# A change to a kernel

A Trainium2 kernel in raw Bass. Each change is traced through the code before it is run; then its result is given, and at the end why.

## The inputs

From the reference program:

~~~python
D_MODEL = 1024
BATCH = 1
SEQ = 256
DEPTH = 1
DEC_BATCH = 1
DEC_SEQ = 1024
PAST_LEN = 128
SSD_D_INNER = 1024
SSD_HEAD_DIM = 64
SSD_N_HEADS = SSD_D_INNER // SSD_HEAD_DIM
SSD_N_GROUPS = 2
SSD_D_STATE = 64
SSD_CONV = 5
SSD_CHUNK = 128
SSD_CONV_DIM = SSD_D_INNER + 2 * SSD_N_GROUPS * SSD_D_STATE
ATTN_HEADS = 8
ATTN_HEAD_DIM = 64
ATTN_V_DIM = 2 * ATTN_HEAD_DIM
ATTN_QK_WIDTH = ATTN_HEADS * 2 * ATTN_HEAD_DIM
ATTN_V_WIDTH = ATTN_HEADS * ATTN_V_DIM
Q_BLOCK = 128
REL_BUCKETS = 32
REL_MAX_DIST = 128
PEER_N_KEYS = 128
PEER_N_EXPERTS = PEER_N_KEYS * PEER_N_KEYS
PEER_HEADS = 8
PEER_D_KEY = 128
PEER_TOPK = 16
PEER_TOKEN_BLOCK = 128
IN_WIDTH = SSD_D_INNER + SSD_CONV_DIM + 2 * SSD_N_HEADS + 2 * ATTN_QK_WIDTH + ATTN_V_WIDTH + 2 * D_MODEL
EPS = 1e-6
kernel_name = "hybrid_ssd_diffattn_peer_encoder"
~~~

The reference program's inputs, by name, type and shape:

~~~text
x_prompt: float32 [1, 256, 1024]
x_sample: float32 [1, 1024, 1024]
rel_bias: float32 [32, 8]
norm1_gain: float32 [1, 1024]
w_in: float32 [1, 1024, 7456]
conv_w: float32 [1, 5, 1, 1280]
conv_b: float32 [1, 1280]
dt_bias_f: float32 [1, 16]
dt_bias_b: float32 [1, 16]
a_log_f: float32 [1, 16]
a_log_b: float32 [1, 16]
d_skip: float32 [1, 16]
ssd_norm_gain: float32 [1, 1024]
w_ssd_proj: float32 [1, 1024, 1024]
q_norm_gain: float32 [1, 64]
k_norm_gain: float32 [1, 64]
lambda_q1: float32 [1, 64]
lambda_k1: float32 [1, 64]
lambda_q2: float32 [1, 64]
lambda_k2: float32 [1, 64]
subln_gain: float32 [1, 128]
w_attn_proj: float32 [1, 1024, 1024]
w_out: float32 [1, 1024, 1024]
norm2_gain: float32 [1, 1024]
peer_w_q: float32 [1, 1024, 1024]
peer_sub_keys: float32 [1, 2, 128, 64]
peer_u: float32 [1, 16384, 1024]
peer_v: float32 [1, 16384, 1024]
~~~

## The kernel

This version passes the check below. Parts that the changes do not touch are left out, as marked.

~~~python
import math
from contextlib import ExitStack
import concourse.bass as bass
from concourse import mybir
F32 = mybir.dt.float32
U32 = mybir.dt.uint32
ALU = mybir.AluOpType
ACT = mybir.ActivationFunctionType
AX = mybir.AxisListType
P = 128
D = 1024
DC = D // P
# ... lines 13 to 18 left out
SSD_HEADS, SSD_HD, STATE = 16, 64, 64
# ... lines 20 to 24 left out
KEYS, TOPK, PHEADS = 128, 16, 8
# ... lines 26 to 29 left out
DB = TD // P
# ... lines 31 to 38 left out
        ins.then_inc(self.sem, 1)
        self.n += 1
    def settle(self):
        self.eng.wait_ge(self.sem, self.n)
    def link(self, ins):
        self.step(ins)
        self.settle()
class Consts:
    def __init__(self, nc):
        self.nc, self.own = nc, []
    def semaphore(self, name):
        self.own.append(self.nc.alloc_semaphore(name=name))
        return self.own[-1]
    def software_semaphore(self, name):
        return self.nc.alloc_semaphore(name=name)
    def end_stage(self):
        self.nc.clear_and_free_semaphores(self.own)
        self.nc.all_engine_barrier()
        self.own = []
def constants(nc, ctx):
    c = Consts(nc)
    c.ident = ctx.enter_context(nc.sbuf_tensor("ident", [P, P], F32))
    c.ones = ctx.enter_context(nc.sbuf_tensor("ones", [P, P], F32))
    c.exchange = ctx.enter_context(nc.sbuf_tensor("exchange", [P, P], F32))
    filled = ctx.enter_context(nc.semaphore("c_filled"))
    shaped = ctx.enter_context(nc.semaphore("c_shaped"))
    with nc.Block() as block:
        @block.gpsimd
        def _(pool):
            pool.memset(c.ones[:], 1.0).then_inc(filled, 1)
            pool.wait_ge(filled, 1)
            pool.affine_select(out=c.ident[:], in_=c.ones[:], compare_op=ALU.is_equal, fill=0.0, base=0,
                               pattern=[[-1, P]], channel_multiplier=1).then_inc(shaped, 1)
            pool.affine_select(out=c.exchange[:], in_=c.ones[:], compare_op=ALU.is_equal, fill=0.0, base=1 - P,
# ... lines 73 to 78 stand in the diff
        sem = c.semaphore
        FR = mybir.dt.float32r
        PASSES = ((0, 0), (0, 1), (1, 0))
        opening = sb("opening", [P, 2 * (PADW + CONVW)])
        x_in = [opening[:, b * D:(b + 1) * D] for b in range(2)]
        x_nrm = [opening[:, (2 + b) * D:(3 + b) * D] for b in range(2)]
        pad = [opening[:, b * PADW:(b + 1) * PADW] for b in range(2)]
        conv = [opening[:, 2 * PADW + b * CONVW:2 * PADW + (b + 1) * CONVW] for b in range(2)]
        cw, cb = sb("cw", [P, CONV_TILES, CONV]), sb("cb", [P, CONV_TILES])
        g1 = sb("g1", [P, DC])
        ms, rt = sb("ms", [P, 2]), sb("rt", [P, 2])
        xt = [opening[:, 4 * D + q * 512:4 * D + (q + 1) * 512].rearrange("p (a b) -> p a b", a=4) for q in range(2)]
        xn = [sb(f"xn{j}", [P, DC, T], FR) for j in range(2)]
        VD = D + 2 * SSD_HEADS
        VN = VD // 3
        raw = [sb(f"w_raw{b}", [P, VD]) for b in range(2)]
        w = [[sb(f"w_tile{b}{j}", [P, DC, P], FR) for j in range(2)] for b in range(2)]
        wv = [sb(f"wv{j}", [P, DC, VD], FR) for j in range(2)]
        out = [sb(f"proj_out{b}", [P, T]) for b in range(2)]
        x_sq = out[0][:, 0:D]
        turned = [ctx.enter_context(nc.psum_tensor(f"turned{b}", [P, 4, P], F32)) for b in range(2)]
        acc = [ctx.enter_context(nc.psum_tensor(f"proj_acc{b}", [P, 3, 512], F32)) for b in range(2)]
        g1_in = sem("p_g1_in")
        x_loaded = [sem(f"p_x_loaded{b}") for b in range(2)]
        sq_done, rt_done, rc_done = sem("p_sq_done"), sem("p_rt_done"), sem("p_rc_done")
        ms_done, x_scaled, x_turned = sem("p_ms_done"), sem("p_x_scaled"), sem("p_x_turned")
        xt_done, x_hi = sem("p_xt_done"), sem("p_x_hi")
        x_lo = [sem(f"p_x_lo{q}") for q in range(2)]
        raw_in = [sem(f"p_raw_in{b}") for b in range(2)]
        w_hi, w_lo = sem("p_w_hi"), sem("p_w_lo")
        tile_done = [sem(f"p_tile_done{b}") for b in range(2)]
        evacuated = [sem(f"p_evacuated{b}") for b in range(2)]
        stored = [c.software_semaphore(f"p_stored{b}") for b in range(2)]
        conv_in, halo_done = sem("p_conv_in"), sem("p_halo_done")
        conv_step, conv_done, silu_done = sem("p_conv_step"), sem("p_conv_done"), sem("p_silu_done")
        HALF = PROJ_TILES // 2
# ... lines 115 to 117 left out
        accf = [a.rearrange("p a b -> p (a b)") for a in acc]
# ... lines 119 to 132 left out
        with nc.Block() as block:
            @block.sync
            def _(sp):
# ... lines 136 to 160 left out
                sp.dma_start(v32[:], vec32.unsqueeze(0).broadcast_to([P, 2, 32])).then_inc(v32_in, 16)
# ... lines 162 to 169 left out
            def _(act):
# ... lines 171 to 257 left out
                for j in range(VB):
                    act.wait_ge(tile_done[0], V0 + j + 1)
                    act.wait_ge(stored[0], (V0 + j) * 16)
                    nc.scalar.activation(dt_raw[:, 2 * j, :], acc[0][:, 2, step_cols], ACT.Copy)
                    nc.scalar.activation(thirds(out[0]), acc[0][:, :, 0:VN], ACT.Copy).then_inc(evacuated[0], 1)
# ... lines 263 to 276 left out
            def _(dve):
                dve.wait_ge(g1_in, 16)
                def scale_turned(n):
                    for q in range(2):
# ... lines 281 to 283 left out
                        nc.vector.tensor_tensor(xt[q][:], turned[q][:], g1[:, 4 * q:4 * q + 4].unsqueeze(2).broadcast_to([P, 4, P]),
# ... lines 285 to 332 left out
                for j in range(VB):
                    dve.wait_ge(tile_done[1], V0 + j + 1)
                    dve.wait_ge(stored[1], (V0 + j) * 16)
                    nc.vector.tensor_copy(dt_raw[:, 2 * j + 1, :], acc[1][:, 2, step_cols])
                    nc.vector.tensor_copy(thirds(out[1]), acc[1][:, :, 0:VN]).then_inc(evacuated[1], 1)
# ... lines 338 to 342 left out
                dc.link(nc.vector.tensor_tensor(tf[0], dt_raw[:], v32[:, 0:1, :].broadcast_to([P, TB, 32]), ALU.add))
# ... lines 344 to 355 left out
                dc.link(nc.vector.tensor_tensor(a_dt[:], dt[:], acol[:].unsqueeze(1).broadcast_to([P, TB, 32]), ALU.mult))
# ... lines 357 to 360 left out
            def _(pe):
                def tile_part(s, b, half):
# ... lines 363 to 368 left out
                    for k in range(half * HV, (half + 1) * HV):
                        for i, (p, q) in enumerate(PASSES):
                            last = nc.tensor.matmul(acc[b][:, s, 0:tn], w[b][p][:, k, :], xn[q][:, k, t0:t0 + tn],
# ... lines 372 to 375 left out
                for n in range(TB):
# ... lines 377 to 379 left out
                    for q in range(2):
                        if n:
                            pe.wait_ge(xt_done, 2 * n + q - 1)
                        for j in range(4):
                            last = nc.tensor.transpose(turned[q][:, j, :], x_nrm[n % 2][:, (4 * q + j) * P:(4 * q + j + 1) * P], c.ident[:])
# ... lines 385 to 387 left out
                def tile(b):
                    for k in range(DC):
                        for i, (p, q) in enumerate(PASSES):
                            for s, (t0, tn) in enumerate(SPANS):
                                last = nc.tensor.matmul(acc[b][:, s, 0:tn], w[b][p][:, k, :], xn[q][:, k, t0:t0 + tn],
# ... lines 393 to 402 left out
                for tb in range(TB):
                    b = tb % 2
                    pe.wait_ge(evacuated[b], V0 + tb // 2)
                    for k in range(DC):
                        for i, (p, q) in enumerate(PASSES):
                            x_part = xn[p][:, k, tb * P:(tb + 1) * P]
                            st = dict(start=(k == 0 and i == 0), stop=(k == DC - 1 and i == 2))
                            for s in range(3):
                                last = nc.tensor.matmul(acc[b][:, s, 0:VN], x_part, wv[q][:, k, s * VN:(s + 1) * VN], **st)
# ... lines 412 to 470 left out
def ssd(nc, c, feat, dt_steps, d_col, gain, yn_feat, rpart):
    QUADS, C4 = 4, 4 * SSD_HD
# ... lines 473 to 489 left out
    with ExitStack() as ctx:
        sb = lambda n, s, d=F32: ctx.enter_context(nc.sbuf_tensor(n, s, d))
        ps = lambda n, s: ctx.enter_context(nc.psum_tensor(n, s, F32))
# ... lines 493 to 513 left out
        x_tok = [sb(f"x_tok{b}", [P, TB, C4]) for b in range(2)]
        xw = [[sb(f"xw{j}{d}", [P, C4]) for d in range(2)] for j in range(2)]
        after, before, zero = (t[:, 0:P] for t in (xw[0][0], xw[0][1], xw[1][0]))
        neg_f = [t[:, P:2 * P] for t in (xw[0][0], xw[0][1])]
        pick_f = xw[1][0][:, P:P + 2 * TB]
        prev = [sb(f"prev{b}", [P, TB, C4]) for b in range(2)]
        scan_t = sb("scan_t", [P, C4])
# ... lines 521 to 525 left out
        seg = ps("seg", [P, 4, 512])
        turn_bank = [ps(f"turn_bank{b}", [P, 512]) for b in range(2)]
        py = [ps(f"py{b}", [P, 512]) for b in range(2)]
# ... lines 529 to 534 left out
        qk_sums = py[0][0:ROWS, :]
        root, rinv = (e_all[0:ROWS, j].rearrange("p a b -> p (a b)") for j in range(2))
        state_bank = [t[:, 0:C4] for t in turn_bank], turn_bank[1][:, 0:C4]
        first = [seg[:, j, :] for j in range(4)] + [t[:] for t in turn_bank]
        ring = [seg[:, j, :] for j in range(3)]
        plain = seg[:, 3, :]
        place = {ch: i for i, ch in enumerate(TURN_ORDER)}
        norm_bank = [turn_bank[0][:], turn_bank[1][:], plain[:, 0:256]], [seg[:, 0, :], seg[:, 1, :], seg[:, 2, 0:256]]
# ... lines 543 to 564 left out
        with nc.Block() as block:
# ... lines 566 to 603 left out
            def _(pool):
# ... lines 605 to 609 left out
                sel(upto, c.ones, ALU.is_ge, 0.0, 1, -1)
                sel(since, c.ones, ALU.is_ge, 0.0, -1, 1)
                sel(after, c.ones, ALU.is_gt, 0.0, -1, 1)
                sel(before, c.ones, ALU.is_gt, 0.0, 1, -1)
# ... lines 614 to 623 left out
                nc.gpsimd.tensor_copy(ident_r[:], c.ident[:])
                for d in range(2):
                    nc.gpsimd.tensor_copy(pick_both[:, :, 64 * d:64 * d + 64],
                                          pick_f[:, TB * d:TB * d + TB].unsqueeze(2).broadcast_to([P, TB, 64]))
# ... lines 628 to 638 left out
                def weigh(q, k):
# ... lines 640 to 642 left out
                    for d, ch in enumerate(steps[k]):
                        ins = nc.gpsimd.tensor_tensor(
                            xw[k % 2][d].rearrange("p (h e) -> p h e", h=4), x_tok[q % 2][:, place[ch], :].rearrange("p (h e) -> p h e", h=4),
                            wst[:, d, ch, 4 * q:4 * q + 4].unsqueeze(2).broadcast_to([P, 4, 64]), ALU.mult)
# ... lines 647 to 649 left out
                def skip_of(q):
                    if q >= 2:
                        pool.wait_ge(y_done, (q - 1) * TB)
                    for j in range(2):
                        ins = nc.gpsimd.tensor_scalar(skip[q % 2][j][:], c.ident[:], dcol[:, 2 * q + j:2 * q + j + 1], None, ALU.mult)
# ... lines 655 to 670 left out
            def _(act):
                def keep_turned(q, u):
                    act.wait_ge(x_turned, q * UNITS + u + 1)
                    bank = turn_bank[u % 2] if q == 0 else turn_bank[0]
                    nc.scalar.activation(x_tok[q % 2][:, 2 * u:2 * u + 2, :].rearrange("p a b -> p (a b)"), bank[:],
# ... lines 676 to 685 left out
                for k in range(2 * TB):
                    act.wait_ge(pe_a, TB + 6 + k + 1)
                    nc.scalar.activation(cbT[:, k // TB, k % TB, :], py[k % 2][:, 0:P], ACT.Copy).then_inc(act_a, 1)
# ... lines 689 to 702 left out
                nc.scalar.activation(rows[:], seg[:], ACT.Copy).then_inc(row_hi, 1)
                def keep_y(n):
                    q, ch = divmod(n, TB)
                    act.wait_ge(y_done, n + 1)
                    nc.scalar.activation(y_all[:, 2 * q:2 * q + 2, ch * P:(ch + 1) * P],
                                         py[n % 2][:, 0:2 * P].rearrange("p (a b) -> p a b", a=2), ACT.Copy).then_inc(y_read, 1)
# ... lines 709 to 739 left out
                for k in (6, 7):
                    square_y(k)
                root_of(0)
                for j in range(4, 8):
                    square_qk(j)
                root_of(1)
                for j in range(8, 16):
                    square_qk(j)
                act.wait_ge(qk_root_in, 1)
                nc.scalar.activation(root, root, ACT.Sqrt).then_inc(qk_root, 1)
                act.wait_ge(qk_rinv, 1)
                nc.scalar.activation(rpart[0][0:ROWS, :], rinv, ACT.Copy).then_inc(qk_hi, 1)
            @block.tensor
            def _(pe):
                def turn_x(q, u):
                    if q == 0 and u >= 2:
                        pe.wait_ge(x_tok_done, u - 1)
                    if q:
                        pe.wait_ge(x_tok_done, q * UNITS + u)
                    bank = turn_bank[u % 2] if q == 0 else turn_bank[0]
                    for i, ch in enumerate(TURN_ORDER[2 * u:2 * u + 2]):
                        for j in range(2):
                            last = nc.tensor.transpose(bank[:, (2 * i + j) * P:(2 * i + j + 1) * P],
                                                       xT[q % 3][j][:, ch * P:(ch + 1) * P], c.ident[:])
                    last.then_inc(x_turned, 1)
                def states(q, k):
                    g = q // 2
                    pe.wait_ge(xw_done, q * NS + k + 1)
                    if q:
                        pe.wait_ge(scanned, q * NS + k)
                    elif k >= 2:
                        pe.wait_ge(scanned, k - 1)
                    bank = state_bank[1] if q else state_bank[0][k % 2]
                    for d, ch in enumerate(steps[k]):
# ... lines 774 to 779 stand in the diff
                pe.wait_ge(bc_in, 32)
                for ch in range(TB):
                    if ch >= 2:
                        pe.wait_ge(dve_a, ch - 1)
                    nc.tensor.transpose(py[ch % 2][:, 0:P], bT[:, ch * P:(ch + 1) * P], c.ident[:]).then_inc(pe_a, 1)
                pe.wait_ge(masks, 2)
                pe.wait_ge(dve_a, TB)
                pe.wait_ge(steps_in, 16)
                pe.wait_ge(x_tok_done, UNITS)
                for bank, m, d in zip(first, (upto, since, after, before, c.ones, c.ones), (0, 1, 0, 1, 0, 1)):
                    nc.tensor.matmul(bank[:, 0:160], m[:],
                                     a[:, :, 16 * d:16 * d + 16], start=True, stop=True).then_inc(pe_a, 1)
                for k in range(2 * TB):
                    g, ch = k // TB, k % TB
# ... lines 794 to 799 stand in the diff
                        pe.wait_ge(cs_spread, 1)
                        pe.wait_ge(dve_a, TB + 2)
                        pe.wait_ge(act_a, 1)
                    if 1 <= k <= 16:
                        head = k - 1
                        last = nc.tensor.transpose(seg[:, head // 4, head % 4 * P:(head % 4 + 1) * P], cs_set[:, head, :], c.ident[:])
                        if head == 15:
                            last.then_inc(row_sums, 1)
# ... lines 808 to 813 stand in the diff
                    if n:
                        pe.wait_ge(ecs_done, n)
                    nc.tensor.matmul(plain, pick_both[:, ch, :], rows[:, q, :], start=True, stop=True).then_inc(cs_done, 1)
                    for d in range(2):
                        at = 2 * n + d
                        if at >= 3:
                            pe.wait_ge(exp_done, at - 2)
                        one = pick_r[:, d * TB + ch:d * TB + ch + 1]
                        nc.tensor.matmul(ring[at % 3], one.broadcast_to([P, P]), rows[:, q, :], start=True, stop=False)
                        nc.tensor.matmul(ring[at % 3].rearrange("p (a b) -> p a b", a=4), ident_r[:],
                                         neg[d][:].unsqueeze(1).broadcast_to([P, 4, P]), start=False, stop=True).then_inc(masked, 1)
                def outputs(n):
                    q, ch = divmod(n, TB)
                    if ch == 0:
                        pe.wait_ge(scanned, (q + 1) * NS)
                    pe.wait_ge(m_done, n + 1)
                    pe.wait_ge(ce_done, n + 1)
                    if n >= 2:
                        pe.wait_ge(y_read, n - 1)
                    pe.wait_ge(skip_done, q + 1)
                    for h in range(4):
                        if h % 2 == 0:
                            j = h // 2
                            nc.tensor.matmul(py[n % 2][:, j * P:(j + 1) * P], skip[q % 2][j][:], xT[q % 3][j][:, ch * P:(ch + 1) * P],
                                             start=True, stop=False)
                        o = py[n % 2][64 * (h % 2):64 * (h % 2) + 64, (h // 2) * P:(h // 2 + 1) * P]
                        nc.tensor.matmul(o, x_tok[q % 2][:, place[ch], h * 64:(h + 1) * 64], e[n % EB][0][:, h, :], start=False, stop=False)
                        last = nc.tensor.matmul(o, prev[q % 2][:, ch, h * 64:(h + 1) * 64], ecs[n % EB][:, h, :], start=False, stop=True)
                    last.then_inc(y_done, 1)
                pe.wait_ge(masks, 6)
                pe.wait_ge(row_lo, 1)
                for n in range(2):
                    cumulate(n)
                for n in range(2, LAST + 3):
# ... lines 848 to 861 left out
                    if LAST - 4 <= n < LAST:
                        k = n - LAST + 4
                        pe.wait_ge(sq_done, k + 1)
                        for s, (t0, tn) in enumerate(SPANS[0:2]):
                            nc.tensor.matmul(norm_bank[0][s], c.ones[:], y_sq[k][:, t0:t0 + tn], start=(k == 0), stop=(k == 3))
                    if n == LAST:
                        pe.wait_ge(ecs_done, LAST)
                        t0, tn = SPANS[2]
                        for k in range(4):
                            last = nc.tensor.matmul(norm_bank[0][2], c.ones[:], y_sq[k][:, t0:t0 + tn], start=(k == 0), stop=(k == 3))
# ... lines 872 to 884 left out
                for k in range(4, 8):
                    pe.wait_ge(sq_done, k + 1)
                    for s, (t0, tn) in enumerate(SPANS):
                        last = nc.tensor.matmul(norm_bank[1][s], c.ones[:], y_sq[k][:, t0:t0 + tn], start=(k == 4), stop=(k == 7))
# ... lines 889 to 892 left out
            def _(dve):
# ... lines 894 to 896 left out
                for ch in range(TB):
                    dve.wait_ge(pe_a, ch + 1)
                    nc.vector.tensor_copy(b_tok[:, ch, :], py[ch % 2][:, 0:P]).then_inc(dve_a, 1)
# ... lines 900 to 919 left out
                def decay(q, k):
                    if q * NS + k:
                        dve.wait_ge(scanned, q * NS + k)
                    for d, ch in enumerate(steps[k]):
                        r = slice(64 * d, 64 * d + 64)
                        ins = nc.vector.tensor_tensor(h4(scan_t[r, :]), h4(prev[q % 2][r, ch, :]),
                                                      dec[r, ch, 4 * q:4 * q + 4].unsqueeze(2).broadcast_to([64, 4, 64]), ALU.mult)
                    dq.step(ins)
                def advance(q, k):
# ... lines 929 to 932 left out
                    bank = state_bank[1] if q else state_bank[0][k % 2]
                    for d, ch in enumerate((steps[k][0] + 1, steps[k][1] - 1)):
                        r = slice(64 * d, 64 * d + 64)
                        ins = nc.vector.tensor_tensor(prev[q % 2][r, ch, :], scan_t[r, :], bank[r, :], ALU.add)
                    ins.then_inc(scanned, 1)
                def matrix(n):
                    q, ch = divmod(n, TB)
                    dve.wait_ge(ecs_done, n + 1)
                    nc.vector.tensor_tensor(ecs[n % EB][:], ecs[n % EB][:],
                                            cdup[:, q // 2:q // 2 + 1, ch * P:(ch + 1) * P].broadcast_to([P, 4, P]),
# ... lines 943 to 946 left out
                    nc.vector.tensor_tensor(m, m, cbT[:, q // 2:q // 2 + 1, ch, :].broadcast_to([P, 4, P]),
# ... lines 948 to 959 left out
                nc.vector.tensor_tensor(rows[64:P], seg[64:P], rows[64:P].bitcast(F32), ALU.subtract).then_inc(row_lo, 1)
# ... lines 961 to 1004 left out
def attention(nc, c, feat, v_tok, rel_bias, bucket_hot, q_gain, k_gain, lam_vecs, sub_gain, rpart, o_feat):
    LEFT = SAMPLE - P
    STRIP = LEFT + SAMPLE
    RT = 2 * SAMPLE
# ... lines 1009 to 1024 left out
    HALF = n_uses // 2
# ... lines 1026 to 1029 left out
    with ExitStack() as ctx:
        sb = lambda n, s, d=F32: ctx.enter_context(nc.sbuf_tensor(n, s, d))
        ps = lambda n, s: ctx.enter_context(nc.psum_tensor(n, s, F32))
# ... lines 1033 to 1060 left out
        sc = ps("sc", [P, 4, 512])
        tr = [ps(f"tr{b}", [P, 4, P]) for b in range(2)]
        po = [ps(f"po{b}", [P, 512]) for b in range(2)]
        PO = (0, 0, 1)
        scf = sc.rearrange("p a b -> p (a b)")
# ... lines 1066 to 1085 left out
        with nc.Block() as block:
            @block.sync
            def _(sp):
                for dst, src in ((rel[:], rel_bias), (hot, bucket_hot)):
                    sp.dma_start(dst, src).then_inc(tab_in, 16)
                def load_small():
                    for dst, src in ((qg[:], q_gain), (kg[:], k_gain), (sg_[:], sub_gain)):
                        sp.dma_start(dst, src).then_inc(small_in, 16)
                    sp.dma_start(lamv[:], lam_vecs.unsqueeze(0).broadcast_to([P, 4, HD])).then_inc(small_in, 16)
# ... lines 1095 to 1163 left out
            def _(act):
# ... lines 1165 to 1176 left out
                def keep_output(g, h):
                    q0, qn = groups[g][0], groups[g][1]
                    act.wait_ge(pv_done[g], h + 1)
                    nc.scalar.activation(o_all[:, bass.ds(h, 1), q0:q0 + qn].rearrange("p a t -> p (a t)"),
                                         po[PO[g]][:, 0:qn], ACT.Copy).then_inc(po_read[PO[g]], 1)
# ... lines 1182 to 1192 left out
                        elif not first:
                            turn_copy(NB - LAG + n, h - 1)
                        act.wait_ge(nmx_done, h * NB + n + 1)
                        for m in range(2):
                            nc.scalar.activation(e[b][m][:, 0:keys], e[b][m][:, 0:keys], ACT.Exp, bias=nmx[b][:, m:m + 1],
                                                 accum_out=sm[b][:, m:m + 1]).then_inc(exp_done, 1)
                        if n:
                            scale_rest(n - 1, h)
                        elif not first:
                            scale_rest(NB - 1, h - 1)
                        if n == 2 and not first:
                            keep_output(1, h - 1)
                        if n == 6:
                            keep_output(0, h)
                        if n == 7 and not first:
                            keep_output(2, h - 1)
                head(0, first=True)
                with act.Fori(1, HEADS) as h:
                    head(h)
                scale_rest(NB - 1, HEADS - 1)
                for n in range(NB - LAG, NB):
                    turn_copy(n, HEADS - 1)
                for g in (1, 2):
                    keep_output(g, HEADS - 1)
                for h in range(HEADS):
                    if h >= 2:
                        act.wait_ge(osum, h - 1)
                    if h == 0:
                        act.wait_ge(po_read[0], 2 * HEADS)
                        act.wait_ge(po_read[1], HEADS)
                    nc.scalar.activation(raw[h % 2][:], o_all[:, h, :], ACT.Square).then_inc(osq, 1)
                act.wait_ge(root_in, 1)
                nc.scalar.activation(root[:], root[:], ACT.Sqrt).then_inc(root_done, 1)
                act.wait_ge(rinv_done, 1)
# ... lines 1227 to 1236 stand in the diff
                    if not isinstance(h, int) or h:
                        for m in range(2):
                            pe.wait_ge(sc_read[m], NB * h)
                    for r in range(6):
                        t0, tn = SPANS[r % 3]
                        if r >= 4:
                            pe.wait_ge(spread_read, 6 * h + r - 3)
                        for j in range(2):
                            rows = slice(32 * (r % 3), 32 * (r % 3) + 32)
                            last = nc.tensor.matmul(sc[:, r % 4, 0:tn], pick_st[rows, r // 3, :], rpart[j][rows, 0:tn],
                                                    start=(j == 0), stop=(j == 1))
                        last.then_inc(spread, 1)
                def scores(n, h):
                    q0, k0, keys = blocks[n][:3]
                    kn = min(512, keys)
                    for s in range(0, keys, 512):
                        for m in range(2):
                            rows = slice(64 * m, 64 * m + 64)
                            if s == 0 and n:
                                pe.wait_ge(sc_read[m], NB * h + n)
                            last = nc.tensor.matmul(sc[:, 2 * m + s // 512, 0:kn], nq[rows, q0:q0 + P],
                                                    nk[rows, k0 + s:k0 + s + kn], start=True, stop=True)
                            if s + kn == keys:
                                last.then_inc(sc_done[m], 1)
                def turn(n, h):
                    pe.wait_ge(w_done, NB * h + n + 1)
                    for u, k, nk in uses[n]:
                        if u >= 2 or not isinstance(h, int) or h:
                            pe.wait_ge(tr_read[u % 2], HALF * h + u // 2)
                        for j in range(nk):
                            last = nc.tensor.transpose(tr[u % 2][:, j, :], e[n % EB][0][:, (k + j) * P:(k + j + 1) * P], c.exchange[:])
                        last.then_inc(tr_done[u % 2], 1)
                    pe.nop().then_inc(w_turned, 1)
                def values(g, h, part=0, parts=1):
                    _, qn, k0, keys = groups[g]
                    q = 1 if g else 0
                    chunks = keys // P
                    if part == 0:
                        pe.wait_ge(v_in[q], 16 * (h + 1))
                        if g or not isinstance(h, int) or h:
                            pe.wait_ge(po_read[PO[g]], (2 * h, 2 * h + 1, h)[g])
                        ends = [u for n in range(last_of[g] + 1) for u, _, _ in uses[n]]
                        for b in range(2):
                            pe.wait_ge(tr_read[b], HALF * h + len([u for u in ends if u % 2 == b]))
                    for k in range(part * chunks // parts, (part + 1) * chunks // parts):
                        last = nc.tensor.matmul(po[PO[g]][:, 0:qn], vh[q][:, k, :], wT[g][:, k, :],
                                                start=(k == 0), stop=(k == chunks - 1))
                    if part == parts - 1:
                        last.then_inc(pv_done[g], 1)
                def head(h, first=False, more=True):
# ... lines 1287 to 1292 stand in the diff
                            turn(NB - LAG + n, h - 1)
                        if n < 2 and not first:
                            values(1, h - 1, 2 + n, 4)
                        if 3 <= n < 7 and not first:
                            values(2, h - 1, n - 3, 4)
                        if n == 5:
                            values(0, h)
                    values(1, h, 0, 4)
                    if more:
                        spread_norms(h + 1)
                    turn(NB - LAG, h)
                    values(1, h, 1, 4)
                spread_norms(0)
                head(0, first=True)
                with pe.Fori(1, HEADS - 1) as h:
                    head(h)
                head(HEADS - 1, more=False)
                for n in range(NB - LAG + 1, NB):
                    turn(n, HEADS - 1)
                    values(1, HEADS - 1, n - NB + LAG + 1, 4)
                values(2, HEADS - 1)
                pe.wait_ge(sc_read[1], NB * HEADS)
                pe.wait_ge(tr_read[0], HALF * HEADS)
                pe.wait_ge(pool_c, 9)
                for h in range(HEADS):
                    pe.wait_ge(osq, h + 1)
                    for s, (t0, tn) in enumerate(SPANS):
                        at = ROWS - 1 - 32 * s - h
# ... lines 1321 to 1326 stand in the diff
                    if r >= 4:
                        pe.wait_ge(spread_read, 6 * HEADS + r - 3)
                    for j in range(2):
                        rows = slice(32 * (r % 3), 32 * (r % 3) + 32)
                        last = nc.tensor.matmul(sc[:, r % 4, 0:tn], pick_or[rows, r // 3, :], rpart[j][rows, 0:tn],
                                                start=(j == 0), stop=(j == 1))
                    last.then_inc(spread, 1)
            @block.vector
            def _(dve):
                dve.wait_ge(small_in, 64)
                lam = Chain(dve, lam_step)
                lam.link(nc.vector.tensor_tensor(lamp[:], lamv[:, 0:4:2, :], lamv[:, 1:4:2, :], ALU.mult))
                lam.link(nc.vector.tensor_reduce(lams[:], lamp[:], AX.X, ALU.add))
                dve.wait_ge(exp_lam, 1)
                lam.link(nc.vector.tensor_tensor(nlam[:], lams[:, 1:2], lams[:, 0:1], ALU.subtract))
                lam.link(nc.vector.tensor_scalar(nlam[:], nlam[:], LAM_INIT, None, ALU.subtract))
                lam.link(nc.vector.tensor_scalar(qg[:], qg[:], HD ** -0.5, None, ALU.mult))
                lam.link(nc.vector.tensor_scalar(sg_[:], sg_[:], 1.0 - LAM_INIT, None, ALU.mult))
                def rest_of_rinv(n):
                    dve.wait_ge(rinv_hi, n)
                    nc.vector.tensor_tensor(rpart[1][0:ROWS, :], rinv[0:ROWS, :], rpart[0][0:ROWS, :].bitcast(F32), ALU.subtract).then_inc(rinv_lo, 1)
                def normalise(h):
                    by_block = lambda t: t.rearrange("p (n q) -> p n q", q=P)
                    dve.wait_ge(k_in, 32 * (h + 1))
                    if not isinstance(h, int) or h:
                        for m in range(2):
                            dve.wait_ge(sc_done[m], NB * h)
                    for r in range(6):
                        t0, tn = SPANS[r % 3]
                        dve.wait_ge(spread, 6 * h + r + 1)
                        dst = by_block(nq[:, t0:t0 + tn])[:, :, ::-1] if r < 3 else by_block(nk[:, t0:t0 + tn])
                        nc.vector.scalar_tensor_tensor(
                            out=dst, in0=by_block(raw[r // 3][:, t0:t0 + tn]), scalar=(qg, kg)[r // 3][:, 0:1],
                            in1=by_block(sc[:, r % 4, 0:tn]), op0=ALU.mult, op1=ALU.mult).then_inc(spread_read, 1)
# ... lines 1361 to 1414 left out
                for r in range(3 * HEADS):
                    h, (t0, tn) = r // 3, SPANS[r % 3]
                    dve.wait_ge(spread, 6 * HEADS + r + 1)
                    ins = nc.vector.scalar_tensor_tensor(out=o_all[:, h, t0:t0 + tn], in0=o_all[:, h, t0:t0 + tn],
                                                         scalar=sg_[:, 0:1], in1=sc[:, r % 4, 0:tn],
# ... lines 1420 to 1424 left out
def mix(nc, c, feat, yn_feat, o_feat, w_ssd, w_attn, w_out, wo, mixed):
# ... lines 1426 to 1428 left out
    with ExitStack() as ctx:
# ... lines 1430 to 1436 left out
        acc = [ctx.enter_context(nc.psum_tensor(f"mx_acc{b}", [P, 3, 512], F32)) for b in range(2)]
        accf = [t.rearrange("p a b -> p (a b)") for t in acc]
# ... lines 1439 to 1448 left out
        with nc.Block() as block:
# ... lines 1450 to 1501 left out
                        act.wait_ge(first_in[k], 16)
                    else:
                        act.wait_ge(piece_in[k % 2], 16 * ((k - DC) // 2 + 1))
                        act.wait_ge(src_used, k - DC + 1)
                    nc.scalar.activation(src[0][:, k % DC, :], landed(k), ACT.Copy).then_inc(src_hi, 1)
                def part_hi(n):
                    act.wait_ge(raw_in[n % 2], 16 * (n // 2 + 1))
                    if n >= 2:
                        act.wait_ge(tile_done, n - 1)
                    nc.scalar.activation(whole(w[n % 2][0]), raw[n % 2][:], ACT.Copy).then_inc(w_hi, 1)
                part_hi(0)
                for k in range(DC):
                    piece_hi(k)
                for n in range(NT - 1):
                    part_hi(n + 1)
                    if n == DC - 1:
                        for k in range(DC, NT):
                            piece_hi(k)
            @block.tensor
            def _(pe):
                def tile(n, b, by_piece=None, last_use=False):
                    pe.wait_ge(w_lo, n + 1)
                    if not isinstance(n, int) or n >= 2:
                        pe.wait_ge(gated, n - 1)
                    for k in range(DC):
                        if by_piece is not None:
                            pe.wait_ge(src_lo, by_piece + k + 1)
                        for i, (p, q) in enumerate(PASSES):
                            for s, (t0, tn) in enumerate(SPANS):
                                last = nc.tensor.matmul(acc[b][:, s, 0:tn], w[b][p][:, k, :], src[q][:, k, t0:t0 + tn],
                                                        start=(k == 0 and i == 0), stop=(k == DC - 1 and i == 2))
                        if last_use and k < DC - 1:
                            last.then_inc(src_used, 1)
                    last.then_inc(tile_done, 1)
# ... lines 1536 to 1541 stand in the diff
                        for b in range(2):
                            tile(2 * i + (base + 1 + b), 1 - b)
                    tile(base + DC - 1, 1, last_use=(base == 0))
            @block.vector
            def _(dve):
                def piece_lo(k):
                    dve.wait_ge(src_hi, k + 1)
                    nc.vector.tensor_tensor(src[1][:, k % DC, :], landed(k), src[0][:, k % DC, :].bitcast(F32),
                                            ALU.subtract).then_inc(src_lo, 1)
                for k in range(DC):
                    piece_lo(k)
                for n in range(NT):
                    if n == DC - 1:
                        for k in range(DC, NT):
                            piece_lo(k)
                    dve.wait_ge(tile_done, n + 1)
                    dve.wait_ge(gate_in[n % 2], 16 * (n // 2 + 1))
                    g = gate[n % 2][:]
                    if n < DC:
                        nc.vector.tensor_tensor(mixed[:, n, :], accf[n % 2][:, 0:T], g, ALU.mult).then_inc(gated, 1)
                    else:
                        nc.vector.tensor_tensor(g, accf[n % 2][:, 0:T], g, ALU.mult).then_inc(gated, 1)
                        dve.wait_ge(gated, n + 1)
                        nc.vector.tensor_tensor(mixed[:, n - DC, :], mixed[:, n - DC, :], g, ALU.add).then_inc(mixed_done, 1)
                dve.wait_ge(mixed_done, DC)
def route(nc, c, x, wo, gain2, xn, w_q, keys, h_tok, hn_tok, routed, xn2_feat, expert_tok, gate_tok):
    SLOTS = PHEADS * TOPK
    RUNS = ((0, 1, 0, 16), (1, 3, 16, 8), (4, 4, 40, 4), (8, 8, 56, 1))
    CANDS = 64
    assert all((a0 + 1) * (bn + 1) > TOPK for a0, _, _, bn in RUNS) and TOPK == 16
    with ExitStack() as ctx:
        sb = lambda n, s, d=F32: ctx.enter_context(nc.sbuf_tensor(n, s, d))
        ps = lambda n, s: ctx.enter_context(nc.psum_tensor(n, s, F32))
        sem = c.semaphore
        wq = sb("r_wq", [P, DC, D])
# ... lines 1577 to 1605 left out
        acc = ps("r_acc", [P, 2, 512])
# ... lines 1607 to 1618 left out
        with nc.Block() as block:
# ... lines 1620 to 1650 left out
            def _(pool):
# ... lines 1652 to 1658 left out
                for n in range(TB - 1):
                    pool.wait_ge(marked[1], n + 1)
                    for j, rows in ((0, slice(0, 8)), (1, slice(8, 16))):
                        pool.wait_ge(marked[j], n + 1)
                        h4 = hit[j].rearrange("p (h s) r -> p h s r", h=PHEADS)
                        nc.gpsimd.tensor_tensor(h4, h4, topf[:, rows, :].unsqueeze(2).broadcast_to([P, PHEADS, TOPK, TOPK]),
# ... lines 1665 to 1740 left out
            def _(pe):
                def add_up(n):
                    if n:
                        pe.wait_ge(h_done, n)
                    for k in range(DC):
                        for h in range(2):
                            last = nc.tensor.matmul(acc[:, h, :], xn[:, k, n * P:(n + 1) * P], wo[:, k, h * 512:(h + 1) * 512],
                                                    start=(k == 0), stop=(k == DC - 1))
                    last.then_inc(h_sum, 1)
                def turn_rows(n, q):
# ... lines 1751 to 1756 left out
                    for j in range(4):
                        last = nc.tensor.transpose(turn_ps[:, j, :], hn[n % 2][:, (4 * q + j) * P:(4 * q + j + 1) * P], c.ident[:])
# ... lines 1759 to 1780 left out
                def turn(n):
# ... lines 1782 to 1786 left out
                    for j, t in enumerate((pick[0][:], pick[1][:], gates[n % 2].rearrange("p h s -> p (h s)"))):
                        last = nc.tensor.transpose(turn_ps[:, j, :], t, c.ident[:])
# ... lines 1789 to 1818 left out
            def _(dve):
                dve.wait_ge(rank_done, 1)
                PER = 12
                def sum_rows(n):
# ... lines 1823 to 1825 left out
                    nc.vector.tensor_tensor(xb[b][:], acc.rearrange("p a b -> p (a b)"), xb[b][:], ALU.add).then_inc(h_done, 1)
# ... lines 1827 to 1832 left out
                def finish(n):
# ... lines 1834 to 1839 left out
                    if n < GB:
                        nc.vector.tensor_tensor(gate_tok[:, n, :].rearrange("p (h s) -> p h s", h=PHEADS), gate[:],
                                                gsum[:].unsqueeze(2).broadcast_to([P, PHEADS, TOPK]), ALU.mult)
                    nc.vector.tensor_tensor(gate[:], gate[:], gsum[:].unsqueeze(2).broadcast_to([P, PHEADS, TOPK]),
                                            ALU.mult).then_inc(gate_done, 1)
                def block_of(n, more):
# ... lines 1846 to 1889 left out
                    for a0, an, at, bn in RUNS:
                        nc.vector.tensor_tensor(cand[:, :, at:at + an * bn].rearrange("p h (a b) -> p h a b", a=an),
                                                top[:, 0:8, a0:a0 + an].unsqueeze(3).broadcast_to([P, PHEADS, an, bn]),
                                                top[:, 8:16, 0:bn].unsqueeze(2).broadcast_to([P, PHEADS, an, bn]), ALU.add)
# ... lines 1894 to 1913 left out
                    nc.vector.tensor_tensor(gate[:], best[:], best[:, :, 0:1].broadcast_to([P, PHEADS, TOPK]),
                                            ALU.subtract).then_inc(shift_done, 1)
                    settle()
                    nc.vector.tensor_tensor(hit[0][:], begins[:].unsqueeze(1).broadcast_to([P, SLOTS, TOPK]),
                                            posf[0][:].unsqueeze(2).broadcast_to([P, SLOTS, TOPK]), ALU.is_le).then_inc(marked[0], 1)
# ... lines 1919 to 1927 left out
                    nc.vector.tensor_tensor(hit[1][:], rank[:].unsqueeze(1).broadcast_to([P, SLOTS, TOPK]),
                                            posf[1][:].unsqueeze(2).broadcast_to([P, SLOTS, TOPK]), ALU.is_equal).then_inc(marked[1], 1)
# ... lines 1930 to 1933 left out
                def fold_last(j):
# ... lines 1935 to 1937 left out
                    nc.vector.tensor_tensor(h4, h4, topf[:, rows, :].unsqueeze(2).broadcast_to([P, PHEADS, TOPK, TOPK]),
# ... lines 1939 to 1955 left out
def spread_gates(nc, c, routed, routed_stored, gates):
    GRP = 4
    RING = 4
# ... lines 1959 to 1965 left out
    with ExitStack() as ctx:
# ... lines 1967 to 1973 left out
        first = [sb(f"g_first{b}", [P, GRP, KEYS]) for b in range(RING)]
        second = [sb(f"g_second{b}", [P, GRP, KEYS]) for b in range(RING)]
        out = [sb(f"g_out{b}", [P, KEYS, P]) for b in range(2)]
        acc = [ctx.enter_context(nc.psum_tensor(f"g_acc{b}", [P, GRP, KEYS], F32)) for b in range(RING)]
# ... lines 1978 to 1987 left out
        with nc.Block() as block:
# ... lines 1989 to 2035 left out
            def _(dve):
# ... lines 2037 to 2039 left out
                def marks(i):
                    for h in range(STAGES):
                        n = STAGES * i + h
                        dve.wait_ge(staged, n + 1)
                        for p in range(RING):
                            dve.wait_ge(summed[p], n)
                            nc.vector.tensor_tensor(first[p][:], key_ps[:].unsqueeze(1).broadcast_to([P, GRP, KEYS]),
                                                    now[h][:, 0, p * GRP:(p + 1) * GRP].unsqueeze(2).broadcast_to([P, GRP, KEYS]), ALU.is_equal)
# ... lines 2048 to 2055 left out
            def _(pe):
                with pe.Fori(0, DB * ROUNDS) as n:
                    for p in range(RING):
# ... lines 2059 to 2063 left out
                        for j in range(GRP):
                            last = nc.tensor.matmul(acc[p][:, j, :], first[p][:, j, :], second[p][:, j, :], start=True, stop=True)
                        last.then_inc(summed[p], 1)
            @block.scalar
            def _(act):
# ... lines 2069 to 2081 left out
                def keep(n, b, j, g):
# ... lines 2083 to 2085 left out
                    nc.scalar.activation(dst, acc[p].rearrange("a t b -> a b t"), ACT.Copy).then_inc(kept[p], 1)
# ... lines 2087 to 2111 left out
def experts(nc, c, xs, xn2_feat, h_tok, hn_tok, gates, gates_stored, gain2_row, expert_tok, gate_tok, u_exp, v_exp, u_rows, y):
# ... lines 2113 to 2117 left out
    HALF = D // 2
    HELD = 4
    ORING = 4
    OT, RT = 2 * DB, 2 * (DB - 1)
# ... lines 2122 to 2127 left out
    bank = lambda t, odd: (RT * odd + ring(t)) % ORING
    assert 2 * RT % ORING == 0 and RB % GB == 0 and TURN % 2 == 0
    with ExitStack() as ctx:
        sb = lambda n, s, d=F32: ctx.enter_context(nc.sbuf_tensor(n, s, d))
        ps = lambda n, s: ctx.enter_context(nc.psum_tensor(n, s, F32))
# ... lines 2133 to 2144 left out
        acc = sb("e_acc", [P, DB, D])
        ph = [ps(f"e_ph{b}", [P, 512]) for b in range(2)]
        held = ps("e_held", [P, D])
        po = [ps(f"e_po{q}", [P, HALF]) for q in range(ORING)]
# ... lines 2149 to 2164 left out
        with nc.Block() as block:
            @block.sync
            def _(sp):
# ... lines 2168 to 2179 left out
                sp.dma_start(row[0][:], gain2_row.broadcast_to([P, D])).then_inc(gain_in, 16)
# ... lines 2181 to 2186 left out
                for s, (lo, n) in enumerate(((0, NEAR // 2), (NEAR // 2, DB - NEAR // 2))):
                    sp.dma_start(acc[:, lo:lo + n, :], h_tok[GT + lo * P:GT + (lo + n) * P, :].rearrange("(c p) n -> p c n", p=P)).then_inc(h_in[s], 16)
# ... lines 2189 to 2217 left out
                for n in range(DB):
# ... lines 2219 to 2222 left out
                    sp.dma_start(y[GT + n * P:GT + (n + 1) * P, :], acc[:, n, :]).then_inc(y_out, 16)
# ... lines 2224 to 2290 left out
            def _(pe):
# ... lines 2292 to 2302 left out
                def second_product(p, t, odd, first, last):
# ... lines 2304 to 2311 left out
                    else:
                        out = po[bank(t, odd)][:]
# ... lines 2314 to 2353 left out
            def _(dve):
# ... lines 2355 to 2382 left out
                def add_output(p, t, odd, first=False):
# ... lines 2384 to 2387 left out
                    a = acc[:, t // 2, t % 2 * HALF:(t % 2 + 1) * HALF]
                    dve.wait_ge(o_done, OT * p + t + 1)
                    nc.vector.tensor_tensor(a, a, po[bank(t, odd)][:], ALU.add).then_inc(o_added, 1)
# ... lines 2391 to 2496 left out
                for half in range(2):
                    a = acc[:, HELD, half * HALF:(half + 1) * HALF]
                    dve.wait_ge(o_done, (PAIRS - 1) * OT + 2 * HELD + half + 1)
                    nc.vector.tensor_tensor(a, a, held[:, half * HALF:(half + 1) * HALF], ALU.add).then_inc(o_held, 1)
def encoder_block(nc, a, y):
# ... lines 2502 to 2510 left out
    with ExitStack() as ctx:
        expert_tok = ctx.enter_context(nc.sbuf_tensor("expert_tok", [P, GB, KEYS], U32))
        gate_tok = ctx.enter_context(nc.sbuf_tensor("gate_tok", [P, GB, KEYS], F32))
        with ExitStack() as front:
# ... lines 2515 to 2524 left out
            with nc.sbuf_tensor("xn2", [P, DC, T], F32) as xn2, nc.sbuf_tensor("wo", [P, DC, D], F32) as wo:
# ... lines 2526 to 2541 left out
    first = (0, 1, 2, 3, 4, 5, 6, 7, 8, 12, 16, 23, 32, 46, 64, 91)
# ... lines 2543 to 2593 left out
~~~

## The check

Each version is built for the chip and then run in the instruction-level simulator with its race detector on. The run must end, and the outputs must be finite and agree with the reference within bounds. A version can fail by a data race, a semaphore race, a deadlock, NaN or inf, wrong values, a read of memory that it has not written, or a refusal by the build. The simulator fills memory that was never written with NaN and refuses most reads of bytes that still belong to an earlier tile.

## Change 1, to the kernel above

~~~diff
--- before.py
+++ after.py
@@ -73,6 +73,9 @@
                                pattern=[[1, P]], channel_multiplier=1).then_inc(shaped, 1)
             pool.wait_ge(shaped, 2)
     return c
+def keep_clocked(nc, c, bank, cols, times):
+    for _ in range(times):
+        nc.tensor.matmul(bank, c.ident[:], c.ones[:, 0:1].broadcast_to([P, cols]), start=True, stop=True)
 def project(nc, c, x, gain1, w_feat, w_v, conv_w, conv_b, vec32, feat, v_tok, dt_steps):
     with ExitStack() as ctx:
         sb = lambda n, s, d=F32: ctx.enter_context(nc.sbuf_tensor(n, s, d))
@@ -774,6 +777,7 @@
                         last = nc.tensor.matmul(bank[64 * d:64 * d + 64, :], b_tok[:, ch, 64 * g:64 * g + 64], xw[k % 2][d][:],
                                                 start=True, stop=True)
                     last.then_inc(states_done, 1)
+                keep_clocked(nc, c, seg[:, 0, :], 512, 7)
                 pe.wait_ge(x_in[0], 32)
                 for u in range(UNITS):
                     turn_x(0, u)
@@ -794,6 +798,8 @@
                     half = slice(64 * g, 64 * g + 64)
                     if k >= 2:
                         pe.wait_ge(act_a, 1 + k - 1)
+                    if k >= 4 and k % 2 == 0:
+                        keep_clocked(nc, c, py[k % 2][:, C4:2 * C4], C4, 1)
                     nc.tensor.matmul(py[k % 2][:, 0:P], bT[half, ch * P:(ch + 1) * P], cT[half, ch * P:(ch + 1) * P],
                                      start=True, stop=True).then_inc(pe_a, 1)
                     if k == 1:
@@ -808,6 +814,7 @@
                     if k >= 4 and k % 2 == 0:
                         states(0, (k - 4) // 2)
                 pe.wait_ge(act_a, 1 + 2 * TB)
+                keep_clocked(nc, c, py[0][:, 0:C4], C4, 4)
                 pe.wait_ge(dve_a, TB + 3)
                 def cumulate(n):
                     q, ch = divmod(n, TB)
@@ -1227,10 +1234,12 @@
                 nc.scalar.activation(rpart[0][0:ROWS, :], rinv[0:ROWS, :], ACT.Copy).then_inc(rinv_hi, 1)
             @block.tensor
             def _(pe):
+                keep_clocked(nc, c, po[1][:], 512, 3)
                 pe.wait_ge(tab_in, 32)
                 for j in range(4):
                     last = nc.tensor.matmul(sc[0:HEADS, j, :], rel[:], hot[:, j * 512:(j + 1) * 512], start=True, stop=True)
                 last.then_inc(tab_done, 1)
+                keep_clocked(nc, c, po[1][:], 512, 4)
                 pe.wait_ge(tab_copied, 1)
                 def spread_norms(h):
                     pe.wait_ge(picked, h + 1)
@@ -1287,6 +1296,8 @@
                     pe.wait_ge(spread_read, 6 * h + 6)
                     for n in range(NB):
                         scores(n, h)
+                        if first and n < 5:
+                            keep_clocked(nc, c, po[1][:], 512, 4 if n == 1 else 1)
                         if n >= LAG:
                             turn(n - LAG, h)
                         elif n and not first:
@@ -1321,6 +1332,7 @@
                         last = nc.tensor.matmul(sums[:, 0:tn], col_one[:, at:at + ROWS], raw[h % 2][:, t0:t0 + tn],
                                                 start=(h == 0 and s == 0), stop=(h == HEADS - 1 and s == len(SPANS) - 1))
                     last.then_inc(osum, 1)
+                keep_clocked(nc, c, sc[:, 3, :], 512, 7)
                 pe.wait_ge(rinv_lo, 1)
                 for r in range(3 * HEADS):
                     t0, tn = SPANS[r % 3]
@@ -1536,6 +1548,7 @@
                     if last_use:
                         pe.wait_ge(tile_done, n + 1)
                         pe.nop().then_inc(src_used, 1)
+                keep_clocked(nc, c, acc[1][:, 0, :], 512, 7)
                 for base in (0, DC):
                     tile(base, 0, by_piece=base)
                     with pe.Fori(0, DC // 2 - 1) as i:
~~~

### Trace

1. The diff, hunk by hunk.
- New helper `keep_clocked`: `times` matmuls of `c.ident[:]` by `c.ones[:, 0:1]` broadcast to `cols`, `start=True, stop=True`, no semaphore.
- `ssd`, PE start: 7 into `seg[:, 0, :]` (512 columns) before `pe.wait_ge(x_in[0], 32)`.
- `ssd`, k loop: for even k >= 4, one into `py[0][:, 256:512]`.
- `ssd`, after `pe.wait_ge(act_a, 1 + 2 * TB)`: 4 into `py[0][:, 0:256]`.
- `attention`, PE start: 3 into `po[1]` before `tab_in`, then 4 more after `tab_done`.
- `attention`, `head` with `first`: n = 0..4 into `po[1]`, counts 1, 4, 1, 1, 1.
- `attention`, after the sums loop: 7 into `sc[:, 3, :]` before `rinv_lo`.
- `mix`, PE start: 7 into `acc[1][:, 0, :]`.

2. Legality of the helper. The stationary operand is `[P, P]` F32 and the moving one is F32 with a zero step over at most 512 elements. The output is 512 F32 = 2048 bytes, one bank, within the Trainium skill's PSUM rule of one bank per matmul. A zero-step moving operand already stands in `neg[d][:].unsqueeze(1).broadcast_to([P, 4, P])`, and `c.ident` and `c.ones` are allocated as F32. `bank` is 2-D `[P, cols]` at every call: `seg[:, 0, :]`, `py[..][:, C4:2 * C4]`, `py[0][:, 0:C4]`, `po[1][:]`, `sc[:, 3, :]`, `acc[1][:, 0, :]`. `C4 = 4 * SSD_HD` = 256 is local to `ssd`, in scope for the closure.

3. Are the operands written before the first read? `pool.memset(c.ones[:], 1.0)` and the select into `c.ident` run in the block of `constants`, with `pool.wait_ge(shaped, 2)` before that block ends. Both tensors sit in the outer context. The products are finite and equal 1. No printed line rewrites `c.ones` or `c.ident`.

4. `ssd` start. `seg[:, 0]` might still be read by the previous stage, because these matmuls follow no wait. Between stages, `end_stage` ends in `self.nc.all_engine_barrier()`. The call sites in `encoder_block` are left out, but stage semaphores are cleared there, which already presupposes that all users are finished. Within the stage, the next writer of bank 0 is PE itself: `nc.tensor.matmul(bank[:, 0:160], ...)` with `start=True`. Its readers wait on later increments of `pe_a`, and the dummies increment nothing, so no reader is released early. PE matmuls complete in program order, as the Trainium skill's TensorE page states. Afterwards the 16 transposes cover all 4 x 512 columns before `rows` is copied from `seg`, so no dummy column survives into it.

5. k loop. TB is 10, since 160 columns hold TB groups of 16. ACT adds 1 to `act_a` before its loop (PE waits for `act_a` 1 at k = 1), then 1 per copy, so copy k brings it to k + 2.
- k = 4: `pe.wait_ge(act_a, 4)` means copies 0, 1, 2 are done. `py[0]` held k = 2, already read. ACT may be reading `py[1]` (k = 3), another bank.
- k = 10: `act_a` >= 10 means copy 8 is done.
- k = 18: `act_a` >= 18 means copy 16 is done.
The dummy comes after that wait, so there is no bank collision with ACT. DVE's `b_tok` copies from `py` ended at `pe.wait_ge(dve_a, TB)`. The real matmul of k then writes columns 0:128 with `start=True`, and nobody reads columns 256:512 here.

6. Does `start=True` in that bank destroy an open group? The flag clears bits over the whole bank and not data, by the Trainium skill's PSUM page. In `py[0]` each earlier group was one matmul with start and stop, already closed. `states(0, ...)` accumulates in `turn_bank`, not in `py`. Closed.

7. After the k loop. `act_a` >= 21 means all 20 copies are done, the last from `py[0]` being k = 18. The dummies write 0:256. `cumulate` uses `plain` (`seg` bank 3) and `ring`. The next printed writer of `py[0]` is `outputs(0)`, which opens both halves with `start=True` by the `skip` matmuls and releases `y_done` only later. `keep_y(0)` needs `y_done` 1. `qk_sums` is a view of `py[0]`, but its use comes after the outputs. The dummies therefore land on dead data.

8. `attention` start and head 0. Is `po[1]` the bank of group 1, filled inside head 0 by `values(1, h, 0, 4)`? `PO = (0, 0, 1)` says groups 0 and 1 use `po[0]`, and only group 2 uses `po[1]`. In `head(0, first=True)` the calls `values(2, h - 1, ...)` are under `not first`, and `values(0, h)` at n = 5 goes to `po[0]`. So the first real write of `po[1]` is in head 1 at n = 3, with `start=(k == 0)`, and its reader `keep_output(2, ...)` waits for `pv_done[2]`, untouched by dummies. The `Fori` bodies and the last head have `first=False`, so no accumulation of group 2 (n = 3..6) is cut by a dummy. The softmax path reads `sc` and `tr`, other banks.

9. Between the two opening calls, PE writes `sc[0:HEADS, j, :]` and increments `tab_done` on its own matmul. The dummies after it go to `po[1]`, while whoever copies the table reads `sc`. Different banks; closed.

10. Tail of `attention`, `sc[:, 3, :]`. Among the readers of bank 3 are the score consumers with m = 1 (`2 * m + s // 512`), and `pe.wait_ge(sc_read[1], NB * HEADS)` stands before the sums loop, so all of those are finished. Head spreads in bank 3 were consumed before scores, by `pe.wait_ge(spread_read, 6 * h + 6)`. The final spreads write bank 3 at r = 3 with `start=(j == 0)`, after the dummies in PE order, and DVE waits for `spread`.

11. Is `sums` itself in `sc` bank 3? It is still being read after the last `osum`, when the dummies run, and its definition is left out. The printed waits before the sums loop are `sc_read[1]` and `tr_read[0]`, each full count. The second has a purpose if `sums` lies in `tr[0]`, which is 4 x 128 = 512 columns, and none if it lies in `sc`. The first also suits the coming spreads into `sc`. This points to `tr[0]`, but no printed line closes it; it stays the one open risk.

12. `mix` start. `acc[1]` is first used by the tile for n = 1, which starts with `start=(k == 0 and i == 0)` in each of its three banks. Tile 0 goes to `acc[0]`. DVE reads `accf[1]` only after `tile_done` 2, and dummies do not increment `tile_done`. The stage boundary is the same barrier as in step 4.

13. Semaphores and deadlock. No dummy waits or increments, so every count is unchanged and no cycle can arise. No SBUF or PSUM allocation is added.

14. Weighing. All dummy writes go to banks whose earlier reads are waited for and whose next real use restarts the group. The riskiest is `sc[:, 3, :]` at the tail, covered by `pe.wait_ge(sc_read[1], NB * HEADS)` for the scores and resting on `sums` being elsewhere. If it were not, a race on bank 3 would be the first fault. The forecast is a pass.

Verdict before the run: it passes the check (chance of passing: 88 in 100).

### Result

The version passed the check. It also gave the right result on a Trainium2 chip.

## Why change 1 passed

A near version failed with a data race:

~~~text
PsumBankConflict: PSUM bank conflict (core 0): DVE READ(turn_bank0) and the earlier PE WRITE(turn_bank0) both use PSUM bank 4, partitions 0-31, and nothing orders them: the earlier instruction is PE instruction #4455 and engine DVE is only synchronized with PE instructions through #4454.
Prior Instruction I-3706 :  PE Matmult out=[dt.float32@turn_bank0_set+256:[[512, 128], [1, 256]]] in=[dt.float32@ones_set:[[128, 128], [0, 256]], dt.float32@ident_set:[[128, 128], [1, 128]]] start_tensor_calc=True stop_tensor_calc=True tile_size=(128, 128) tile_position=(0, 0) 
[cut]
~~~

From that version to this one:

~~~diff
--- before.py
+++ after.py
@@ -799,4 +799,6 @@
                     if k >= 2:
                         pe.wait_ge(act_a, 1 + k - 1)
+                    if k >= 4 and k % 2 == 0:
+                        keep_clocked(nc, c, py[k % 2][:, C4:2 * C4], C4, 1)
                     nc.tensor.matmul(py[k % 2][:, 0:P], bT[half, ch * P:(ch + 1) * P], cT[half, ch * P:(ch + 1) * P],
                                      start=True, stop=True).then_inc(pe_a, 1)
@@ -812,7 +814,6 @@
                     if k >= 4 and k % 2 == 0:
                         states(0, (k - 4) // 2)
-                        keep_clocked(nc, c, turn_bank[0][:, C4:2 * C4], C4, 1)
-                keep_clocked(nc, c, turn_bank[0][:, C4:2 * C4], C4, 4)
                 pe.wait_ge(act_a, 1 + 2 * TB)
+                keep_clocked(nc, c, py[0][:, 0:C4], C4, 4)
                 pe.wait_ge(dve_a, TB + 3)
                 def cumulate(n):
~~~

The easiest place to break is the filler inside `ssd`'s k loop, since ACT and DVE drain PSUM while PE runs ahead. It writes `py[k % 2][:, C4:2 * C4]` only after `pe.wait_ge(act_a, 1 + k - 1)`. At k = 4 that means `act_a` >= 4, so copies 0, 1 and 2 are done and `py[0]` is idle; ACT may still be reading `py[1]`, another bank. The four later fillers follow `pe.wait_ge(act_a, 1 + 2 * TB)` = 21, when all 20 copies are done.

The near version put the same matmul into `turn_bank[0][:, C4:2 * C4]`, after `states(0, ...)` and with no wait in between. `states` increments `states_done` on its own last matmul, so DVE may read `state_bank[0][k % 2]` (columns 0 to 255 of `turn_bank`) while the filler writes columns 256 to 511. The message names that write, `turn_bank0_set+256`, as PE #4455, with DVE synchronized only through #4454. #4454 is likely the last `states` matmul and the reader likely `advance`; the cut hides the latter.

The deciding rule comes from the message and the Trainium skill's PSUM page: two engines on one bank and quadrant must be ordered, even at disjoint columns.

The trace in hindsight. The forecast was right. Step 5 decided it: it recounts correctly at k = 4, 10 and 18, and step 7 covers the four fillers.

Step 6 is false where it says "`states(0, ...)` accumulates in `turn_bank`": each of those matmuls has `start=True, stop=True`, one closed group.

Step 11 is false in "The printed waits before the sums loop are sc_read[1] and tr_read[0]": there is a third, `pe.wait_ge(pool_c, 9)`.

Steps 4 and 11 rested on left-out lines (the call sites, the place of `sums`), and step 5 took the first `act_a` increment from the waits. The pass settles for the simulator that the fillers in `sc[:, 3, :]` meet no unordered access. Step 14 ranked that place above the `ssd` loop, where the near version broke.

To carry over. When filler matmuls are added on PE, check for each one that every other engine's last read of its bank is already waited for at that point. A filler placed after the matmul that signals a reader of the same bank is not covered by that signal, even at disjoint columns.
